# A change to a kernel

A Trainium2 kernel in Tile. Each change is traced through the code before it is run; then its result is given, and at the end why.

## The inputs

From the reference program:

~~~python
D_MODEL = 1024
BATCH = 1
SEQ = 256
DEPTH = 2
N_BRANCH = 4
BRANCH_W = D_MODEL // 4
POOL_WINDOWS = (2, 4, 8, 16)
POOL_GW = BRANCH_W // len(POOL_WINDOWS)
CONV_W = 3
DA_HEADS = 4
DA_HEAD_DIM = BRANCH_W // (2 * DA_HEADS)
DA_V_DIM = 2 * DA_HEAD_DIM
ROPE_THETA = 10000.0
Q_BLOCK = 128
SG_CHUNK = 128
SG_GROUPS = 4
SG_GW = BRANCH_W // SG_GROUPS
N_GROUPS = 4
EXPERTS_PER_GROUP = 4
N_EXPERTS = N_GROUPS * EXPERTS_PER_GROUP
TOP_K = 2
EXPERT_HIDDEN = 256
IN_COLS = BRANCH_W + 3 * BRANCH_W + 3 * BRANCH_W + 2 * BRANCH_W + N_BRANCH * D_MODEL
LN_EPS = 1e-5
NEG_INF = -1e30
DEEPNORM_ALPHA = (2 * DEPTH) ** 0.25
DEEPNORM_BETA = (8 * DEPTH) ** -0.25
kernel_name = 'hybrid_gated_pool_conv_diffattn_sgmlp_hmoe'
_drawn_inputs = setup_inputs
def setup_inputs(seed: int = 0) -> dict:
    key = jax.random.key(seed)
    ks = jax.random.split(key, 32)
    f32 = jnp.float32
    L = DEPTH
    def nrm(k, shape, scale):
        return jax.random.normal(k, shape, f32) * scale
    return {
        'x': nrm(ks[0], (BATCH, SEQ, D_MODEL), 1.0),
        'w_in': nrm(ks[1], (L, D_MODEL, IN_COLS), D_MODEL ** -0.5),
        'pool_w': nrm(ks[2], (L, len(POOL_WINDOWS), POOL_GW, POOL_GW), POOL_GW ** -0.5),
        'pool_scale': 1.0 + nrm(ks[3], (L, BRANCH_W), 0.02),
        'conv_w': nrm(ks[4], (L, CONV_W, BRANCH_W), CONV_W ** -0.5),
        'lam_q1': nrm(ks[5], (L, DA_HEAD_DIM), 0.1),
        'lam_k1': nrm(ks[6], (L, DA_HEAD_DIM), 0.1),
        'lam_q2': nrm(ks[7], (L, DA_HEAD_DIM), 0.1),
        'lam_k2': nrm(ks[8], (L, DA_HEAD_DIM), 0.1),
        'subln_g': 1.0 + nrm(ks[9], (L, DA_V_DIM), 0.02),
        'sg_ln_g': 1.0 + nrm(ks[10], (L, BRANCH_W), 0.02),
        'sg_ln_b': nrm(ks[11], (L, BRANCH_W), 0.02),
        'sg_w': nrm(ks[12], (L, SG_GROUPS, SG_CHUNK, SG_CHUNK), SG_CHUNK ** -0.5),
        'sg_b': 1.0 + nrm(ks[13], (L, SG_GROUPS, SG_CHUNK), 0.02),
        'w_branch': nrm(ks[14], (L, N_BRANCH, BRANCH_W, D_MODEL), BRANCH_W ** -0.5),
        'w_o': nrm(ks[15], (L, D_MODEL, D_MODEL), D_MODEL ** -0.5 * DEEPNORM_BETA),
        'ln1_g': 1.0 + nrm(ks[16], (L, D_MODEL), 0.02),
        'ln1_b': nrm(ks[17], (L, D_MODEL), 0.02),
        'w_rg': nrm(ks[18], (L, D_MODEL, N_GROUPS), D_MODEL ** -0.5),
        'b_rg': nrm(ks[19], (L, N_GROUPS), 0.01),
        'w_re': nrm(ks[20], (L, N_GROUPS, D_MODEL, EXPERTS_PER_GROUP), D_MODEL ** -0.5),
        'b_re': nrm(ks[21], (L, N_GROUPS, EXPERTS_PER_GROUP), 0.01),
        'w_gate': nrm(ks[22], (L, N_EXPERTS, D_MODEL, EXPERT_HIDDEN), D_MODEL ** -0.5),
        'w_up': nrm(ks[23], (L, N_EXPERTS, D_MODEL, EXPERT_HIDDEN), D_MODEL ** -0.5),
        'w_down': nrm(ks[24], (L, N_EXPERTS, EXPERT_HIDDEN, D_MODEL), EXPERT_HIDDEN ** -0.5 * DEEPNORM_BETA),
        'ln2_g': 1.0 + nrm(ks[25], (L, D_MODEL), 0.02),
        'ln2_b': nrm(ks[26], (L, D_MODEL), 0.02),
    }
def setup_inputs(seed=0):
    import zlib
    import numpy as np
    out = dict(_drawn_inputs(seed))
    spreads = {}
    factors = {'pool_scale': 8.0,
     'lam_q1': 3.562,
     'lam_k1': 3.184,
     'lam_q2': 3.397,
     'lam_k2': 6.155,
     'subln_g': 7.321,
     'sg_ln_g': 31.405,
     'sg_ln_b': 29.984,
     'sg_b': 21.436,
     'b_rg': 6.313,
     'b_re': 25.624}
    for name, (base, spread) in spreads.items():
        noise = np.random.default_rng([zlib.crc32(name.encode()), seed]).standard_normal(out[name].shape)
        drawn = base * np.exp(spread * noise) if base else spread * noise
        out[name] = __import__('jax').numpy.asarray(drawn.astype(out[name].dtype))
    for name, factor in factors.items():
        out[name] = (out[name] * factor).astype(out[name].dtype)
    return out
~~~

## The kernel

This version passes the check below. Parts that the changes do not touch are left out, as marked.

~~~python
import math
from contextlib import ExitStack, nullcontext
import numpy as np
import concourse.bass as bass
import concourse.tile as tile
from concourse import mybir
from concourse._compat import with_exitstack
F32 = mybir.dt.float32
F32R = mybir.dt.float32r
BF16 = mybir.dt.bfloat16
I32 = mybir.dt.int32
AF = mybir.ActivationFunctionType
OP = mybir.AluOpType
AX = mybir.AxisListType
L = 2
S = 256
D = 1024
P = 128
KD = D // P
ALPHA = (2 * L) ** 0.25
EPS = 1e-5
# ... lines 22 to 28 stand in the diff
NP = NE // 2
CYCLE = RAW + SPL
FIRST = CYCLE + 3
WARM = 10
FIRST_E = 33
C_COS, C_SIN, C_RC, C_IOTA, C_ODD, C_ID, C_REV, C_15 = 0, 256, 512, 544, 800, 802, 930, 934
C_N = 950
W_PS, W_CW, W_SB, W_R, W_WS, W_PW, W_G1, W_B1 = 0, 2, 8, 12, 172, 684, 940, 948
W_N = 956
# ... lines 38 to 44 stand in the diff
            if bi % 2 == 0:
                n.append(("b", br, {0: 1, 3: 2}[br], half))
    n += [("o", kh, half) for kh in range(2) for half in range(2)]
    n += [("g", e, kh) if kh < 2 else ("d", e) for e in range(NE) for kh in range(3)]
    return n
@with_exitstack
def trunk(ctx: ExitStack, tc: tile.TileContext, x, xT, wu, rows, brow, lnp, cst, ut, out):
    nc = tc.nc
    V, A, G, T = nc.vector, nc.scalar, nc.gpsimd, nc.tensor
# ... lines 54 to 56 left out
    raw_p = ctx.enter_context(tc.tile_pool(name="raw", bufs=RAW))
    sp_p = ctx.enter_context(tc.tile_pool(name="sp", bufs=SPL))
    mp = ctx.enter_context(tc.tile_pool(name="mp", bufs=1))
    big = ctx.enter_context(tc.tile_pool(name="big", bufs=1))
    sm = ctx.enter_context(tc.tile_pool(name="sm", bufs=2))
# ... lines 62 to 65 left out
    def nm(s):
        uid[0] += 1
        return f"{s}{uid[0]}"
    def f32(ap):
        return ap.bitcast(F32)
    def split(src, hi, lo, eng=V):
        A.copy(hi, src)
        eng.tensor_tensor(lo, src, f32(hi), op=OP.subtract)
    def psum():
        return ps_mm.tile([P, 512], F32, tag="mm", name=nm("mm"))
    def psumd():
        return ps_dn.tile([P, 512], F32, tag="dn", name=nm("dn"))
    def psum2():
        return [psumd(), psumd()]
    def psums():
        return ps_sm.tile([P, 512], F32, tag="sm", name=nm("ps"))
    class Unit:
        def __init__(self, l, i, pieces=1, raw=None):
            self.raw = raw if raw is not None else raw_p.tile([P, 2048], F32, tag="raw", name=nm("raw"))
            for q in range(pieces):
# ... lines 86 to 105 stand in the diff
            hi, lo = self.half(q)
            return [(hi[:, i * w:(i + 1) * w], lo[:, i * w:(i + 1) * w]) for i in range(k)]
    def begin():
        xr = raw_p.tile([P, 2048], F32, tag="raw", name=nm("xr"))
        thi = big.tile([P, KD, S], F32R, tag="thi", name=nm("thi"))
        tlo = big.tile([P, KD, S], F32R, tag="tlo", name=nm("tlo"))
        u = Unit(0, 0, 0)
        for q in range(4):
            c = slice(q * 512, (q + 1) * 512)
            k = slice(q * 2, q * 2 + 2)
            nc.sync.dma_start(xr[:, c], xT[:, c])
            nc.sync.dma_start(u.raw[:, c], wu[0][:, c])
            split(xr[:, c].rearrange("p (k t) -> p k t", t=S), thi[:, k, :], tlo[:, k, :])
            u.quarter(q)
        return u, thi, tlo
    warm = mp.tile([P, 512], BF16, tag="T16b", name="warm")
    G.memset(warm, 0.0)
    pw_ = psumd()
    for _ in range(WARM):
        T.matmul(pw_, warm[:, :P], warm, start=True, stop=True)
    u_, *first = begin()
    early = [u_, Unit(0, 1, 2), Unit(0, 2), Unit(0, 3)]
    cs = cp.tile([P, C_N], F32, name="cs")
    utb = cp.tile([P, 2, P], BF16, name="utb")
    with tc.issue_after(early[3].load.ins):
        nc.sync.dma_start(cs, cst)
        nc.sync.dma_start(utb, ut)
    oneb = cp.tile([P, P], BF16, name="oneb")
    G.memset(oneb, 1.0)
    onef = cp.tile([P, P], F32, name="onef")
    G.memset(onef, 1.0)
    cos = cs[:, C_COS:C_COS + 256]
    sin = cs[:, C_SIN:C_SIN + 256]
    rc = cs[:, C_RC:C_RC + 32].rearrange("p (j t) -> p j t", j=2)
    iota = cs[:, C_IOTA:C_IOTA + 256]
    ident = cs[:, C_ID:C_ID + 128]
# ... lines 142 to 145 left out
    G.tensor_copy(identb, ident)
    maskb = utb[:, 1, :]
    idr = cp.tile([P, P], F32R, name="idr")
    G.tensor_copy(idr, ident)
    def rstd_of(var, n, tag):
        v = sm.tile([P, n], F32, tag=tag + "v", name=nm("v"))
        V.tensor_scalar(v, var, EPS, None, op0=OP.add)
# ... lines 153 to 156 left out
        for _ in range(3):
# ... lines 158 to 167 left out
    def three(ps, pairs, first=True, last=True):
        n = len(pairs) * 3
        i = 0
        for ah, al, bh, bl in pairs:
            for a, b in ((ah, bh), (al, bh), (ah, bl)):
                T.matmul(ps, a, b, start=(first and i == 0), stop=(last and i == n - 1))
                i += 1
    def stats(src, tag, w):
        st = sm.tile([P, len(src), 6], F32, tag=tag + "st", name=nm("st"))
        for i, s_ in enumerate(src):
# ... lines 178 to 183 left out
    HS = [slice(0, 512), slice(512, 1024)]
    def load_norm(l, i):
        r = []
        for j in range(2):
            r.append(mp.tile([P, D], F32, tag="gate", bufs=2, name=nm("lnp")))
            nc.sync.dma_start(r[j], lnp[l, i + j].partition_broadcast(P))
        return r
    def tr4(src, t, half, ks=range(4)):
# ... lines 192 to 195 left out
    def row_to_channels(src, dst, t, half, ks=range(4)):
        A.copy(dst[:, half * 4 + ks[0]:half * 4 + ks[-1] + 1, t * P:(t + 1) * P], tr4(src, t, half, ks))
    def row_to_parts(src, hi, lo, t, half):
        d = (slice(None), slice(half * 4, half * 4 + 4), slice(t * P, (t + 1) * P))
        split(tr4(src, t, half), hi[d], lo[d])
    class Norm:
# ... lines 202 to 216 left out
        def all(self):
            for _ in range(3):
# ... lines 219 to 222 left out
        def scale(self, xs, g, src):
            return V.scalar_tensor_tensor(xs, src, self.mv[:, 0:1], g, op0=OP.subtract, op1=OP.mult)
        def shift(self, xs, b):
            return V.scalar_tensor_tensor(xs, xs, self.y[:, 0:1], b, op0=OP.mult, op1=OP.add)
    class Router:
# ... lines 228 to 231 left out
        def first(self, s_, src, w):
# ... lines 233 to 247 left out
        def choose(self):
# ... lines 249 to 254 left out
            self.m, o = yield from self.first("1", self.l5, 5)
# ... lines 256 to 262 left out
            self.m2, self.o2 = yield from self.first("2", e2, 4)
# ... lines 264 to 273 left out
        def gate(self):
# ... lines 275 to 277 left out
            A.activation(ge, self.l5[:, 0, :], AF.Exp, bias=ngm, accum_out=gsum)
            d = self.new("d", [4])
            V.tensor_tensor(d, self.m2, self.m[:, 1:], op=OP.subtract)
# ... lines 281 to 286 left out
            A.activation(ed, dm, AF.Exp)
# ... lines 288 to 302 left out
            V.tensor_tensor(self.gh[:, :, 1], self.g16, f32(self.gh[:, :, 0]), op=OP.subtract)
            yield
    def step(gen, n=1):
        for _ in range(n):
# ... lines 307 to 319 left out
    def expert_act(ps, gate, si=None):
        si = si or act_tile()
        A.activation(si, ps[:, 0:256], AF.Silu)
        V.scalar_tensor_tensor(si, ps[:, 256:512], gate, si, op0=OP.mult, op1=OP.mult)
        return si
    def parts_of(ps, yy=None):
        yy = parts_tile() if yy is None else yy
        split(ps, yy[:, 0], yy[:, 1])
        return yy
    def tail(l, x_in, mhi, mlo, rw, wg, sw, unit, last):
        tks = [slice(0, P), slice(P, 2 * P)]
# ... lines 331 to 334 left out
        xh = big.tile([P, 2, D], F32R, tag="thi", name=nm("xh"))
        xl = big.tile([P, 2, D], F32R, tag="tlo", name=nm("xl"))
        po = [[psum(), psum()] for _ in range(2)]
        wo = {}
        for kh in range(2):
            for half in range(2):
                u = unit()
                wo[kh, half] = u.views(0, 2) + u.views(1, 2)
        feed = [(e, j) for p in range(NP + 1) for e, j in
                ([(2 * p + i, j) for j in range(2) for i in range(2)] if p < NP else [])
                + ([(2 * p - 2 + i, 2) for i in range(2)] if p else [])]
        at = {f_: i for i, f_ in enumerate(feed)}
        us = []
        limit = len(feed) + (0 if last else 4)
        def look(n):
            while len(us) < min(n, limit):
                i = len(us)
                if i >= len(feed):
                    us.append(Unit(l + 1, i - len(feed)))
                else:
                    if i == 8:
                        two.append(mp.tile([P, 4096], F32, tag="T16a", name=nm("w2")))
                    if i in (8, 9):
                        r = two[0][:, (i - 8) * 2048:(i - 7) * 2048]
                    elif i == 10:
                        r = big.tile([P, 2048], F32, tag="acc", name=nm("w1"))
                    else:
                        r = None if (i if i < 8 else i - FIRST) % CYCLE in range(RAW) else sp_p.tile([P, 2048], F32, tag="sp", name=nm("wr"))
                    us.append(Unit(l, FIRST_E + 3 * feed[i][0] + feed[i][1], raw=r))
        two = []
        def raw(e, j):
            i = at[e, j]
            look(min(i + FIRST, FIRST + 8) if i < 11 else i + CYCLE)
            return us[i].raw
        def out_part(t, kh, half):
            three(po[t][half], [(mhi[:, 4 * kh + k, tks[t]], mlo[:, 4 * kh + k, tks[t]], *wo[kh, half][k]) for k in range(4)],
                  first=(kh == 0), last=(kh == 1))
        quarter = {}
        def out_quarter(t, half, q):
            c = slice(q * 256, (q + 1) * 256)
            quarter[q] = (po[t][half] if q == 0 else psumd())[:, :256]
            three(quarter[q], [(mhi[:, 4 * kh + k, tks[t]], mlo[:, 4 * kh + k, tks[t]], wo[kh, half][k][0][:, c], wo[kh, half][k][1][:, c])
                                      for kh in range(2) for k in range(4)])
        def res(t, half, st, qs=(0, 1)):
            c = slice(half * 512 + qs[0] * 256, half * 512 + qs[-1] * 256 + 256)
            ps = po[t][half] if len(qs) == 2 else quarter[qs[0]]
            V.scalar_tensor_tensor(x1[:, t, c], x1[:, t, c], ALPHA, ps, op0=OP.mult, op1=OP.add)
            for q in qs:
                V.bn_stats(st[:, 2 * half + q, :], x1[:, t, half * 512 + q * 256:half * 512 + (q + 1) * 256])
        def parts(t, half, n_):
            xs = x1[:, t, HS[half]]
            A.activation(xs, xs, AF.Identity, bias=n_.nmr, scale=n_.y)
            split(xs, xh[:, t, HS[half]], xl[:, t, HS[half]], G)
        def logits(lg, t, ks):
            for k in ks:
                T.matmul(lg, rT[:, k, tks[t]], wg[:, k, 0:20], start=(k == 0), stop=(k == KD - 1))
        Q = [mp.tile([P, NE, CAP], F32R, tag="qk", bufs=2, name=nm("Q")) for _ in range(2)]
# ... lines 392 to 405 left out
        def gather(c, k, t):
            if xg[c] is None:
                xg[c] = mp.tile([P, KD, 512], F32, tag="T16b" if c == 0 else "T16a", name=nm("xg"))
            if t == 0:
                pgs[k] = psumd() if c or k in (4, 6) else psums() if k == 5 else psum()
            for i, xx in enumerate((xh, xl)):
                T.matmul(pgs[k], xx[:, t, k * P:(k + 1) * P], Q[t][:, 8 * c:8 * c + 8, :].rearrange("p e s -> p (e s)"),
                         start=(t == 0 and i == 0), stop=(t == 1 and i == 1))
        def gathered(c, k):
            g_, b_ = rw[:, W_G1 + k:W_G1 + k + 1], rw[:, W_B1 + k:W_B1 + k + 1]
            if k % 2 == 0:
                A.activation(xg[c][:, k, :], pgs[k], AF.Identity, bias=b_, scale=g_)
# ... lines 418 to 420 left out
        def keep_warm(q, n, ps):
            for _ in range(n):
                T.matmul(ps, idr, q[:, 0:8, :].rearrange("p e s -> p (e s)"), start=True, stop=True)
        with manual():
# ... lines 425 to 438 left out
            parts(0, 0, n0)
            parts(0, 1, n0)
# ... lines 441 to 443 left out
            step(c0, 2)
# ... lines 445 to 466 left out
            step(c1, 2)
            n1.offset()
            parts(1, 0, n1)
            parts(1, 1, n1)
# ... lines 471 to 487 left out
            key = sm.tile([P, 16], F32, tag="key", name=nm("key"))
# ... lines 489 to 491 left out
            def slot_gates():
# ... lines 493 to 497 left out
                for j in range(2):
                    r = slice(j * CAP, (j + 1) * CAP)
                    V.tensor_reduce(gs[r, :], gp[r, :, 2 * j:2 * j + 2], axis=AX.X, op=OP.add)
            def counts():
# ... lines 502 to 504 left out
                V.scalar_tensor_tensor(key, cn, 16.0, down15, op0=OP.mult, op1=OP.add)
                V.max(top[:, 0:8], key)
# ... lines 507 to 510 left out
            def spare(i, base, q, gt):
                oh = sm.tile([P, 16], F32, tag="oh", name=nm("oh"))
                V.tensor_scalar(oh, key, top[:, i:i + 1], None, op0=OP.is_equal)
                for t in range(2):
                    sg = sm.tile([P, 2], F32, tag="osg", name=nm("osg"))
                    for j, v in enumerate((rts[t].s16, rts[t].g16)):
# ... lines 517 to 521 left out
            def fetch(i, ww, wd):
                eu = nc.values_load(ei[0:1, i:i + 1], engines=(mybir.EngineType.SP,), min_val=l * NU + FIRST_E,
                                    max_val=l * NU + FIRST_E + 45)
                for j, w in enumerate((ww[:, 0:2048], ww[:, 2048:4096], wd)):
                    nc.sync.dma_start(w, wu[bass.ds(eu + j, 1)].rearrange("a p c -> p (a c)"))
            def gu(p, kh, ps):
                w = [raw(2 * p + j, kh) for j in range(2)]
                for k in range(4):
                    for j in range(2):
                        c = (p % 4) * P + j * CAP
                        T.matmul(ps[j * CAP:(j + 1) * CAP, :], xg[p // 4][:, 4 * kh + k, c:c + CAP],
                                 w[j][:, k * 512:(k + 1) * 512], start=(kh == 0 and k == 0), stop=(kh == 1 and k == 3))
            def down(p, aT, pd, halves=(0, 1)):
                w = [raw(2 * p + j, 2) for j in range(2)]
                for half in halves:
                    for k in range(2):
                        for j in range(2):
                            c = slice(j * CAP, (j + 1) * CAP)
                            T.matmul(pd[half][c, :], aT[:, k, c], w[j][:, k * 1024 + half * 512:k * 1024 + (half + 1) * 512],
                                     start=(k == 0), stop=(k == 1))
            def scatter(p, qt, yy, halves=(0, 1), ts=(0, 1)):
                for half in halves:
                    for t in ts:
                        for i in range(2):
                            T.matmul(acc[t][half], qt[:, tks[t]], yy[half][:, i], start=(p == 0 and i == 0), stop=(p == NP - 1 and i == 1))
            def residual_parts(t):
                hl = big.tile([P, 2, D], F32R, tag="acc", name=nm("hl"))
                A.mul(hl[:, 0], x1[:, t, :], ALPHA)
                V.scalar_tensor_tensor(hl[:, 1], x1[:, t, :], ALPHA, f32(hl[:, 0]), op0=OP.mult, op1=OP.subtract)
                return hl
            def residual_mm(t, hl):
                for half in range(2):
                    for i in range(2):
                        T.matmul(acc[t][half], idr, hl[:, i, HS[half]], start=False, stop=False)
            def start(p):
                ps = psums()
                gu(p, 0, ps)
                return ps
            def turn(p, si, qt=None, aT=None, tp=None):
                tp = psums() if tp is None else tp
                for t in range(2):
                    T.transpose(tp[:, tks[t]], f32(Q[t][:, 2 * p:2 * p + 2, :].rearrange("p e s -> p (e s)")), ident)
# ... lines 564 to 566 left out
                A.copy(aT, tp[:, S:].rearrange("p (j q) -> p j q", j=2))
                qt = qt or slots_tile()
                A.copy(qt, tp[:, :S])
                return qt, aT
            def end(p, ps, si=None):
                gu(p, 1, ps)
                return expert_act(ps, gs[:, p:p + 1], si)
# ... lines 574 to 577 left out
            ps = start(0)
            gu(0, 1, ps)
            slot_gates()
            si = expert_act(ps, gs[:, 0:1])
# ... lines 582 to 588 left out
            todo = None
            more = {1: (0, 1, 2, 3), 2: (4, 5, 6, 7)}
            def pair(p, si, todo, ps=None):
                ps = ps or start(p + 1)
                qt, aT = turn(p, si)
                if todo:
                    scatter(*todo)
                si = end(p + 1, ps)
# ... lines 597 to 601 left out
            si, todo = pair(0, si, None)
            acc = [[psum(), psum()] for _ in range(2)]
            for p in range(1, 4):
                si, todo = pair(p, si, todo)
# ... lines 606 to 608 left out
            oo = big.tile([P, 1040], F32, tag="tlo", name=nm("oo"))
# ... lines 610 to 613 left out
            wd = big.tile([P, 2048], F32, tag="thi", name=nm("od"))
        with tc.If(most > 16 * CAP + 15):
            fetch(0, ww, wd)
        with manual():
            hl = residual_parts(0)
            si, todo = pair(4, si, todo)
            residual_mm(0, hl)
            hl = residual_parts(1)
            si, todo = pair(5, si, todo)
            residual_mm(1, hl)
            gb2 = big.tile([P, 2, D], F32, tag="acc", name=nm("lnp"))
            nc.sync.dma_start(gb2, lnp[l, 2:4].partition_broadcast(P))
            ps = start(7)
            scatter(*todo)
        look(limit)
        qt, si7, yy = slots_tile(), act_tile(), [parts_tile() for _ in range(2)]
        qt7, aT7 = slots_tile(), acts_tile()
        todo = 6, qt, yy
        def turn6():
            return turn(6, si, qt=qt)[1]
        def end6():
            end(7, ps, si7)
        def out6(aT, half):
            pd = {half: psumd()}
            down(6, aT, pd, (half,))
            parts_of(pd[half], yy[half])
# ... lines 640 to 656 stand in the diff
            y = mp.tile([P, 2, D], F32, tag="T16a", name=nm("y"))
# ... lines 658 to 668 stand in the diff
            def done(t, half):
                if last:
                    nc.sync.dma_start(out[t * P:(t + 1) * P, HS[half]], y[:, t, HS[half]])
                else:
                    row_to_parts(y, nhi, nlo, t, half)
            def scale(n_, t, half):
                n_.scale(y[:, t, HS[half]], gb2[:, 0, HS[half]], acc[t][half])
            def shift(n_, t, half):
# ... lines 677 to 687 left out
            if last:
                sq = sm.tile([P, 6], F32, tag="sq", name=nm("sq"))
                mv = sq[:, 4:6]
                for half in range(2):
                    A.activation(y[:, 1, HS[half]], acc[1][half], AF.Identity, accum_out=sq[:, half:half + 1])
# ... lines 693 to 696 left out
                for half in range(2):
                    A.activation(y[:, 1, HS[half]], acc[1][half], AF.Square, bias=nmu, accum_out=sq[:, 2 + half:3 + half])
                scale(n0, 0, 0)
                for half in range(2):
                    ys = y[:, 1, HS[half]]
                    A.activation(ys, acc[1][half], AF.Identity, bias=nmu)
                    G.tensor_tensor(ys, ys, gb2[:, 0, HS[half]], op=OP.mult)
# ... lines 704 to 707 left out
                A.mul(ys, ys, n0.y)
# ... lines 709 to 712 left out
                done(0, 1)
                G.tensor_tensor(ys, ys, gb2[:, 1, HS[0]], op=OP.add)
                n1.newton()
                n1.newton()
                shift(n1, 1, 0)
                done(1, 0)
                shift(n1, 1, 1)
                done(0, 0)
                done(1, 1)
# ... lines 722 to 731 stand in the diff
        return None if last else (x2d, nhi, nlo, us[len(feed):])
    def overflow(topi, counts, spare, fetch, ww, wd, oo, q, gt, x1, acc, pair):
        tks = [slice(0, P), slice(P, 2 * P)]
        rows4 = [slice(j * MORE, (j + 1) * MORE) for j in range(4)]
        xs = oo[:, 0:256].rearrange("p (k s) -> p k s", k=KD)
        xt = oo[:, 256:512]
        su = oo[:, 512:576]
        si = oo[:, 576:704]
        aT = oo[:, 704:768].rearrange("p (k s) -> p k s", k=2)
        yq = sp_p.tile([P, 1280], F32R, tag="sp", name=nm("yq"))
        yo = yq[:, 0:1024].rearrange("p (i b c) -> p i b c", i=2, b=2)
        qt = yq[:, 1024:1280]
        def chunk(i, base, pair=None):
# ... lines 745 to 750 left out
            A.copy(xt, pg)
            if pair:
                at = pair[0]()
            tp = psumd()[:, :S]
            for t in range(2):
                T.transpose(tp[:, tks[t]], q[t], ident)
            V.tensor_copy(qt, tp)
            tp = psumd()[:, :S]
            for h in range(2):
                T.transpose(tp[:, tks[h]], xt[:, tks[h]], ident)
            A.copy(xs.rearrange("p (j h) s -> p h j s", h=2), tp.rearrange("p (h j s) -> p h j s", h=2, j=4))
            gp = psumd()[:, :1]
            for t in range(2):
                T.matmul(gp, q[t], gt[:, t:t + 1], start=(t == 0), stop=(t == 1))
            g_ = sm.tile([P, 1], F32, tag="og", name=nm("og"))
# ... lines 766 to 772 stand in the diff
            for k in range(KD):
                for j in range(4):
                    T.matmul(ps[rows4[j]], xs[:, k, :], wv[:, k, j], start=(k == 0), stop=(k == KD - 1))
            A.activation(su, ps[:, 0, :], AF.Silu)
            V.scalar_tensor_tensor(si.rearrange("p (b c) -> p b c", b=2), ps[:, 1:2, :].to_broadcast([P, 2, 64]), g_[:, 0:1],
# ... lines 778 to 783 stand in the diff
                r = slice(b * 64, b * 64 + 64)
                A.copy(aT[r], tp[r].rearrange("p (k b s) -> p b k s", k=2, b=2)[:, b])
            if pair:
                pair[3]()
            pd = psumd()[:, :256]
            for k in range(2):
                for j in range(4):
                    T.matmul(pd[rows4[j], :], aT[:, k, :], wd[:, k * 1024 + j * 256:k * 1024 + (j + 1) * 256],
                             start=(k == 0), stop=(k == 1))
            for b in range(2):
                A.mul(yo[:, 0, b], pd, odd[:, b:b + 1])
                V.scalar_tensor_tensor(yo[:, 1, b], pd, odd[:, b:b + 1], f32(yo[:, 0, b]), op0=OP.mult, op1=OP.subtract)
            if pair:
                pair[4]()
            for t in range(2):
                for half in range(2):
                    r = slice(half * 64, half * 64 + 64)
                    for i_ in range(2):
                        T.matmul(acc[t][half], qt[r, tks[t]], yo[r, i_].rearrange("p b c -> p (b c)"), start=False, stop=False)
# ... lines 803 to 816 left out
                    experts(i + 1)
        with tc.If(counts[0] > 16 * CAP + 15) as c:
            with manual():
                chunk(0, CAP, pair)
            with tc.If(counts[1] > 16 * CAP + 15):
                past(counts[0], 0, CAP + MORE)
                experts(1)
        with c.Else(), manual():
# ... lines 825 to 831 stand in the diff
        nxt_u = [0]
        def unit():
            i = nxt_u[0]
            nxt_u[0] += 1
            if i < len(early):
                return early[i]
            return Unit(l, i)
        lam_init = 0.8 - 0.6 * math.exp(-0.3 * l)
        tks = [slice(0, P), slice(P, 2 * P)]
        merged = big.tile([P, 2, D], F32, tag="acc", name=nm("acc"))
        mhi = mlo = None
        us = [unit() for _ in range(2)]
        rw = big.tile([P, W_N], F32, tag="rw", name=nm("rw"))
        bc = big.tile([P, B_N], F32, tag="bc", name=nm("bc"))
        with tc.issue_after(early[3].load.ins) if l == 0 else nullcontext():
            nc.sync.dma_start(rw, rows[l])
            nc.sync.dma_start(bc, brow[l].partition_broadcast(P))
        misc = big.tile([P, 2048], F32, tag="xtok", name=nm("misc"))
# ... lines 850 to 873 stand in the diff
        V.tensor_tensor(wg[:, :, 20:40], wr, rw[:, W_B1:W_B1 + 8, None].to_broadcast([P, KD, 20]), op=OP.mult)
        wsum = sm.tile([P, 40], F32, tag="wsum", name=nm("wsum"))
        V.tensor_reduce(wsum, wg.rearrange("p k c -> p c k"), axis=AX.X, op=OP.add)
        pw = psums()[:, :40]
        T.matmul(pw, onef, wsum, start=True, stop=True)
        sw = sm.tile([P, 40], F32, tag="sw", name=nm("sw"))
        V.tensor_copy(sw[:, 0:20], pw[:, 0:20])
        V.tensor_tensor(sw[:, 20:40], pw[:, 20:40], bc[:, B_R:B_R + 20], op=OP.add)
        def proj_ch():
            u = unit()
            res = [psum()[:, :S] for _ in range(2)]
            for q in range(2):
                for j in range(2):
                    c = slice(j * P, (j + 1) * P)
                    three(res[j], [(w[0][:, c], w[1][:, c], thi[:, 4 * q + k, :], tlo[:, 4 * q + k, :])
                                   for k, w in enumerate(u.views(q, 4))], first=(q == 0), last=(q == 1))
# ... lines 890 to 901 left out
        for name in ("q", "k"):
# ... lines 903 to 910 left out
            rot.append(src)
        qr, kr = rot
        A.mul(gsub, bc[:, B_SUB:B_SUB + 256], 1.0 - lam_init)
        def get_lam(after):
# ... lines 915 to 921 left out
            with tc.issue_after(after.ins):
                A.activation(le, ls, AF.Exp)
            lam = sm.tile([P, 1], F32, tag="lm", name=nm("lm"))
            V.tensor_tensor(lam, le[:, 0:1], le[:, 1:2], op=OP.subtract)
# ... lines 926 to 928 left out
        for t in range(2):
            nk = (t + 1) * P
            po = psums()[:, :256]
            for hp in range(2):
                ss = [b.rearrange("p (h k) -> p h k", h=2)[:, :, :nk] for b in psum2()]
                for h in range(2):
                    for m in range(2):
                        r0 = (hp * 2 + m) * 32
                        T.matmul(ss[m][:, h, :], qr[r0:r0 + 32, h, tks[t]], kr[r0:r0 + 32, h, :nk],
# ... lines 938 to 948 left out
                for m in range(2):
                    for h in range(2):
                        ex = A.activation(sc[:, m, h, :], ss[m][:, h, :], AF.Exp, bias=mx[:, m, h:h + 1], scale=SCALE,
# ... lines 952 to 956 left out
                for h in range(2):
                    V.tensor_scalar(sc[:, 1, h, :], sc[:, 1, h, :], den[:, 1, h:h + 1], None, op0=OP.mult)
                    V.scalar_tensor_tensor(sc[:, 0, h, :], sc[:, 0, h, :], den[:, 0, h:h + 1], sc[:, 1, h, :],
                                           op0=OP.mult, op1=OP.subtract)
                tp = psums().rearrange("p (h k) -> p h k", h=2)[:, :, :nk]
                for h in range(2):
                    for kt in range(t + 1):
                        T.transpose(tp[:, h, tks[kt]], sc[:, 0, h, tks[kt]], ident)
                aT = mp.tile([P, 2, 256], F32, tag="aT", bufs=2, name=nm("aT"))[:, :, :nk]
                A.copy(aT, tp)
                for h in range(2):
                    hd = hp + 2 * h
                    for kt in range(t + 1):
                        T.matmul(po[:, hd * 64:(hd + 1) * 64], aT[:, h, tks[kt]], vt[:, kt, hd * 64:(hd + 1) * 64],
                                 start=(kt == 0), stop=(kt == t))
            sq = mp.tile([P, 256], F32, tag="yc", bufs=2, name=nm("sq"))
            A.activation(sq, po, AF.Square, scale=0.125)
# ... lines 974 to 977 left out
            for h in range(4):
                c = slice(h * 64, (h + 1) * 64)
# ... lines 980 to 983 left out
            split(tp[:, :256].rearrange("p (j q) -> p j q", j=2), yh[2][:, :, tks[t]], yl[2][:, :, tks[t]])
# ... lines 985 to 988 left out
        G.memset(ap_[:, :, :PADW], 0.0)
        for j in range(2):
            A.copy(ap_[:, j, PADW:], res[j])
        s2 = ct()
        G.memset(s2[:, :, 0:1], 0.0)
        V.tensor_tensor(s2[:, :, 1:], ap_[:, :, 1:], ap_[:, :, :W1 - 1], op=OP.add)
        s4 = ct()
        G.memset(s4[:, :, 0:2], 0.0)
# ... lines 997 to 1002 left out
        for j, r, sums in ((0, slice(64, 128), s4), (0, slice(0, 64), s2), (1, slice(0, 64), s8), (1, slice(64, 128), s16)):
            V.tensor_tensor(dd[r, j, :16], sums[r, j, PADW:PADW + 16], rc[r, j, :], op=OP.mult)
            V.tensor_scalar(dd[r, j, 16:], sums[r, j, PADW + 16:], rc[r, j, 15:16], None, op0=OP.mult)
        V.tensor_tensor(dd, dd, ap_[:, :, PADW:], op=OP.subtract)
# ... lines 1007 to 1010 left out
        for j in range(2):
            A.mul(dq[:, j, :], pp[:, j, :], rw[:, W_PS + j:W_PS + j + 1])
        split(dq, yh[0], yl[0])
# ... lines 1014 to 1016 left out
        for j in range(2):
            A.copy(gbt[:, j, :], res[j])
        res = proj_ch()
        for j in range(2):
            A.copy(gct[:, j, :], res[j])
        res = proj_ch()
        z = ct()
        G.memset(z[:, :, 0:2], 0.0)
        for j in range(2):
            V.tensor_tensor(z[:, j, 2:2 + S], res[j], gct[:, j, :], op=OP.mult)
        for j in range(2):
            w = [rw[:, W_CW + 3 * j + i:W_CW + 3 * j + i + 1] for i in range(3)]
            A.mul(gct[:, j, :], z[:, j, 0:S], w[0])
            for i in (1, 2):
                V.scalar_tensor_tensor(gct[:, j, :], z[:, j, i:i + S], w[i], gct[:, j, :], op0=OP.mult, op1=OP.add)
        V.tensor_tensor(gct, gct, gbt, op=OP.mult)
        split(gct, yh[1], yl[1])
        wsm = rw[:, W_WS:W_WS + 512].rearrange("p (g t) -> p g t", g=4)
        G.affine_select(wsm, wsm, pattern=[[0, 4], [1, P]], base=0, channel_multiplier=-1,
                        compare_op=OP.is_ge, fill=0.0)
        for t in range(2):
            vv = uv[:, t, 256:]
            mv, rs = stats([vv], "sgl", 256)
            vn = mp.tile([P, 256], F32, tag="yc", bufs=2, name=nm("vn"))
            V.scalar_tensor_tensor(vn, vv, mv[:, 0:1], bc[:, B_SG:B_SG + 256], op0=OP.subtract, op1=OP.mult)
# ... lines 1042 to 1044 left out
            for g in range(4):
                c = slice(g * 64, (g + 1) * 64)
                T.matmul(pg[:, c], wsm[:, g, :], vn[:, c], start=True, stop=True)
            for g in range(4):
                c = slice(g * 64, (g + 1) * 64)
                V.scalar_tensor_tensor(yd[:, c], pg[:, c], rw[:, W_SB + g:W_SB + g + 1], uv[:, t, c],
# ... lines 1051 to 1054 left out
            split(tp[:, :256].rearrange("p (j q) -> p j q", j=2), yh[3][:, :, tks[t]], yl[3][:, :, tks[t]])
        for half in range(2):
            wb = None
            for bi, br in enumerate((0, 1, 3, 2)):
                g_ = mp.tile([P, 2, 512], F32, tag="gate", bufs=2, name=nm("gate"))
                pg = [psum(), psum()]
                for kh in range(2):
                    u = unit()
                    for q in range(2):
                        k0 = kh * 4 + q * 2
                        for t in range(2):
                            three(pg[t], [(thi[:, k0 + k, tks[t]], tlo[:, k0 + k, tks[t]], *w) for k, w in enumerate(u.views(q, 2))],
                                  first=(k0 == 0), last=(k0 == 6))
                for t in range(2):
                    A.activation(g_[:, t, :], pg[t], AF.Sigmoid)
                if bi % 2 == 0:
                    wb = unit()
                pb = psum2()
                for t in range(2):
                    three(pb[t], [(yh[br][:, k, tks[t]], yl[br][:, k, tks[t]], *w) for k, w in enumerate(wb.views(bi % 2, 2))])
# ... lines 1075 to 1082 left out
            for t in range(2):
# ... lines 1084 to 1086 left out
                d = (slice(None), slice(half * 4, half * 4 + 4), tks[t])
                split(tp.rearrange("p (k c) -> p k c", k=4), mhi[d], mlo[d])
        return tail(l, x_in, mhi, mlo, rw, wg, sw, unit, last)
    xt, (thi, tlo) = x, first
    for l in range(L):
        r = layer(l, xt, thi, tlo, l == L - 1, early)
        if r is not None:
            xt, thi, tlo, early = r
def constants():
    c = np.zeros((P, C_N), np.float32)
    half = 16
# ... lines 1098 to 1112 left out
        c[:, C_ODD + b] = np.arange(P) // MORE % 2 == b
    c[:, C_ID:C_ID + 128] = np.eye(P)
    c[:, C_REV:C_REV + 4] = [4, 3, 2, 1]
    c[:, C_15:C_15 + 16] = 15 - np.arange(16)
    u = np.zeros((P, 2, P), np.float32)
    u[:, 0] = i[:, None] < i[None, :]
    u[:, 1] = np.where(i[:, None] >= i[None, :], 0.0, -1e30)
# ... lines 1120 to 1126 stand in the diff
    I = {k: np.asarray(v) for k, v in inputs.items()}
    f = np.float32
    def kt(w):
        k = w.shape[0] // P
        return w.reshape(k, P, w.shape[1]).transpose(1, 0, 2).reshape(P, 2048)
# ... lines 1132 to 1138 stand in the diff
                w = I["w_in"][l][n[3] * 512:(n[3] + 1) * 512, c0:c0 + 512]
            elif n[0] == "b":
                units[l * NU + i] = np.concatenate(
                    [I["w_branch"][l, b][:, n[3] * 512:(n[3] + 1) * 512].reshape(2, P, 512).transpose(1, 0, 2).reshape(P, 1024)
                     for b in n[1:3]], axis=1)
                continue
            elif n[0] == "o":
                w = I["w_o"][l][n[1] * 512:(n[1] + 1) * 512, n[2] * 512:(n[2] + 1) * 512]
            elif n[0] == "g":
                r = slice(n[2] * 512, (n[2] + 1) * 512)
                w = np.concatenate([I["w_gate"][l, n[1]][r], I["w_up"][l, n[1]][r]], axis=1)
            else:
                w = I["w_down"][l, n[1]]
# ... lines 1152 to 1155 left out
    for l in range(L):
        rows[l, :, W_PS:W_PS + 2] = I["pool_scale"][l].reshape(2, P).T
        for j in range(2):
            rows[l, :, W_CW + 3 * j:W_CW + 3 * j + 3] = I["conv_w"][l][:, j * P:(j + 1) * P].T
            for q in range(2):
                rows[l, q * 64:(q + 1) * 64, W_PW + j * P + q * 64:W_PW + j * P + (q + 1) * 64] = I["pool_w"][l, 2 * j + q]
        rows[l, :, W_SB:W_SB + 4] = I["sg_b"][l].T
        wr = np.concatenate([I["w_rg"][l], I["w_re"][l].transpose(1, 0, 2).reshape(D, 16)], axis=1)
        rows[l, :, W_R:W_R + 160] = wr.reshape(KD, P, 20).transpose(1, 0, 2).reshape(P, 160)
        rows[l, :, W_G1:W_G1 + 8] = I["ln1_g"][l].reshape(KD, P).T
        rows[l, :, W_B1:W_B1 + 8] = I["ln1_b"][l].reshape(KD, P).T
        rows[l, :, W_WS:W_WS + 512] = I["sg_w"][l].transpose(2, 0, 1).reshape(P, 512)
        brow[l, B_SUB:B_SUB + 256] = np.tile(I["subln_g"][l], 4)
        brow[l, B_SG:B_SG + 256] = I["sg_ln_g"][l]
        brow[l, B_SBB:B_SBB + 256] = I["sg_ln_b"][l]
        brow[l, B_R:B_R + 4] = I["b_rg"][l]
        brow[l, B_R + 4:B_R + 20] = I["b_re"][l].reshape(16)
        for i, n in enumerate(("lam_q1", "lam_k1", "lam_q2", "lam_k2")):
            brow[l, B_LAM + 32 * i:B_LAM + 32 * (i + 1)] = I[n][l]
        for i, n in enumerate(("ln1_g", "ln1_b", "ln2_g", "ln2_b")):
            lnp[l, i] = I[n][l]
    x = I["x"][0]
    cst, ut = constants()
    arrs = {
        "x": x.reshape(2, P, D).transpose(1, 0, 2),
# ... lines 1181 to 1187 stand in the diff
        arrays[f"in_{name}_dram"] = a
        args.append(nc.dram_tensor(f"in_{name}_dram", a.shape, mybir.dt.from_np(a.dtype), kind="ExternalInput").ap())
    args.append(nc.dram_tensor("out_0_dram", (S, D), F32, kind="ExternalOutput").ap())
    with tile.TileContext(nc, schedule_with_timeline_sim=True) as tc:
        trunk(tc, *args)
    r = run_bass_kernel_spmd(nc, [arrays], core_ids=[0])
    return r.results[0]["out_0_dram"].reshape(1, S, D)
~~~

## The check

Each version is built for the chip and then run in the instruction-level simulator with its race detector on. The run must end, and the outputs must be finite and agree with the reference within bounds. A version can fail by a data race, a semaphore race, a deadlock, NaN or inf, wrong values, a read of memory that it has not written, or a refusal by the build. The simulator fills memory that was never written with NaN and refuses most reads of bytes that still belong to an earlier tile. Tile gives a tile its slot at its first write; tiles of one tag take their slots in the order in which the code first writes them, while other ready work may be reordered; a deadlock over slots is found when the kernel is built.

## Change 1, to the kernel above

~~~diff
--- before.py
+++ after.py
@@ -22,7 +22,7 @@
 NU = 81
 SCALE = 32 ** -0.5
 RAW = 4
-SPL = 8
+SPL = 10
 CAP = 64
 MORE = 32
 NE = 16
@@ -38,7 +38,7 @@
 B_SUB, B_SG, B_SBB, B_R, B_LAM = 0, 256, 512, 768, 788
 B_N = 916
 def unit_names():
-    n = [("p", c) for c in ("u", "vv", "v", "q", "k", "pool", "gb", "gc", "h")]
+    n = [("uv", 0), ("uv", 1)] + [("p", c) for c in ("v", "q", "k", "pool", "gb", "gc", "h")]
     for half in range(2):
         for bi, br in enumerate((0, 1, 3, 2)):
             n += [("t", br, half, 0), ("t", br, half, 1)]
@@ -86,20 +86,23 @@
                 c = slice(q * 2048 // pieces, (q + 1) * 2048 // pieces)
                 self.load = nc.sync.dma_start(self.raw[:, c], wu[l * NU + i][:, c])
             self.parts = {}
-            self.pool = (0, 1) if l > 0 and i < 3 else (1,) if 3 <= i < 9 else ()
         def quarter(self, q):
             if q % 2 == 0:
                 hl = sp_p.tile([P, 2, 1024], F32R, tag="sp", name=nm("sp"))
                 self.parts[q // 2] = (hl[:, 0], hl[:, 1])
             c = slice(q % 2 * 512, q % 2 * 512 + 512)
             split(self.raw[:, q * 512:(q + 1) * 512], *(h[:, c] for h in self.parts[q // 2]))
-        def half(self, q, eng=None):
+        def high(self, q):
+            hl = sp_p.tile([P, 2, 1024], F32R, tag="sp", name=nm("sp"))
+            self.parts[q] = (hl[:, 0], hl[:, 1])
+            A.copy(hl[:, 0], self.raw[:, q * 1024:(q + 1) * 1024])
+        def low(self, q):
+            hi, lo = self.parts[q]
+            V.tensor_tensor(lo, self.raw[:, q * 1024:(q + 1) * 1024], f32(hi), op=OP.subtract)
+        def half(self, q):
             if q not in self.parts:
-                eng = eng or (G if q in self.pool else V)
-                hl = sp_p.tile([P, 2, 1024], F32R, tag="sp", name=nm("sp"))
-                hi, lo = hl[:, 0], hl[:, 1]
-                split(self.raw[:, q * 1024:(q + 1) * 1024], hi, lo, eng)
-                self.parts[q] = (hi, lo)
+                self.high(q)
+                self.low(q)
             return self.parts[q]
         def views(self, q, k):
             w = 1024 // k
@@ -640,17 +643,25 @@
         def turn7():
             scatter(*todo, (1,), (0,))
             turn(7, si7, qt7, aT7, psumd())
+        def ahead(step):
+            for what, i, q in () if last else (
+                    (("high", 0, 0), ("low", 0, 0)), (("high", 0, 1), ("low", 0, 1)), (("high", 1, 0), ("low", 1, 0)),
+                    (("high", 1, 1), ("low", 1, 1), ("high", 2, 0)), (("low", 2, 0), ("high", 2, 1)), (("low", 2, 1),))[step]:
+                getattr(us[len(feed) + i], what)(q)
         overflow(topi, (most, rest), spare, fetch, ww, wd, oo, fq, fg, x1, acc,
-                 (turn6, end6, out6, lambda: scatter(*todo, (0,)), turn7))
+                 (turn6, end6, out6, lambda: scatter(*todo, (0,)), turn7, ahead))
         with manual():
             if last:
                 A.activation(gs[:, 0:1], gs[:, 0:1], AF.Square)
             pd = [psumd(), psumd()]
+            ahead(3)
             down(7, aT7, pd)
             yl_ = big.tile([P, 2, 2, 512], F32R, tag="xtok", name=nm("yl"))
             yy = []
             for half in range(2):
                 yy.append(parts_of(pd[half], yl_[:, half]))
+                if half == 0:
+                    ahead(4)
             scatter(*todo, (1,), (1,))
             for t in range(2):
                 scatter(7, qt7, yy, (0, 1), (t,))
@@ -658,11 +669,6 @@
             if not last:
                 nhi = big.tile([P, KD, S], F32R, tag="thi", name=nm("nhi"))
                 nlo = big.tile([P, KD, S], F32R, tag="tlo", name=nm("nlo"))
-            def split_next(n):
-                for i in n if not last else ():
-                    for q in range(2):
-                        us[len(feed) + i].half(q, G)
-            split_next((0, 1))
             if not last:
                 keep_warm(Q[0], 18, psumd())
             st = [sm.tile([P, 2, 6], F32, tag=f"lnst{t}", name=nm("st")) for t in range(2)]
@@ -722,10 +728,11 @@
             else:
                 norm2(0)
                 for half in range(2):
+                    done(0, half)
+                for half in range(2):
                     V.bn_stats(st[1][:, half, :], acc[1][half])
-                    done(0, half)
-                split_next((2, 3))
                 norm2(1)
+                ahead(5)
                 for half in range(2):
                     done(1, half)
                 nc.sync.dma_start(x2d, y)
@@ -766,7 +773,9 @@
             V.tensor_copy(g_, gp)
             if pair:
                 pair[1]()
+                pair[5](0)
                 pair[2](at, 0)
+                pair[5](1)
             bank = psumd()
             ps = bank[:, :P].rearrange("p (g c) -> p g c", g=2)
             wv = ww.rearrange("p (k g j c) -> p k j g c", k=KD, g=2, j=4)
@@ -778,6 +787,7 @@
                                    su[:, None, :].to_broadcast([P, 2, 64]), op0=OP.mult, op1=OP.mult)
             if pair:
                 pair[2](at, 1)
+                pair[5](2)
             tp = bank[:, P:2 * P]
             T.transpose(tp, si, ident)
             for b in range(2):
@@ -825,7 +835,9 @@
             at = pair[0]()
             pair[1]()
             for half in range(2):
+                pair[5](half)
                 pair[2](at, half)
+            pair[5](2)
             pair[3]()
             pair[4]()
     def layer(l, x_in, thi, tlo, last, early):
@@ -850,24 +862,26 @@
         uv = misc[:, 0:1024].rearrange("p (t c) -> p t c", t=2)
         vt = misc[:, 1024:1536].rearrange("p (t c) -> p t c", t=2)
         gsub = misc[:, 1536:1792]
+        us.append(unit())
         ps = {}
-        for i, q, t in [(i, q, t) for i in range(2) for q in range(4) for t in range(2)] if l == 0 else \
-                [(i, q, t) for t in range(2) for i in range(2) for q in range(4)]:
-            if q == 0:
-                ps[i, t] = psum()[:, :256]
-            w = us[i].views(q // 2, 4)[q % 2 * 2:q % 2 * 2 + 2]
-            three(ps[i, t], [(thi[:, 2 * q + k, tks[t]], tlo[:, 2 * q + k, tks[t]], *w[k]) for k in range(2)],
-                  first=(q == 0), last=(q == 3))
-            if q == 3:
-                A.activation(uv[:, t, i * 256:(i + 1) * 256], ps[i, t], AF.Gelu_apprx_tanh)
-        u = unit()
-        pv = [psum()[:, :256] for _ in range(2)]
-        for q in range(2):
-            for t in range(2):
-                three(pv[t], [(thi[:, 4 * q + k, tks[t]], tlo[:, 4 * q + k, tks[t]], *w) for k, w in enumerate(u.views(q, 4))],
+        order = [(i, q, t) for i in range(2) for q in range(4) for t in range(2)] + [(2, q, t) for q in range(2) for t in range(2)]
+        if l > 0:
+            order.sort(key=lambda x: x[2])
+        for i, q, t in order:
+            if i < 2:
+                if (i, q) == (0, 0):
+                    ps[t] = psum()
+                k = 4 * i + q
+                three(ps[t], [(thi[:, k, tks[t]], tlo[:, k, tks[t]], *us[i].views(q // 2, 2)[q % 2])], first=(k == 0), last=(k == 7))
+                if k == 7:
+                    A.activation(uv[:, t, :], ps[t], AF.Gelu_apprx_tanh)
+            else:
+                if q == 0:
+                    ps[t] = psum()[:, :256]
+                three(ps[t], [(thi[:, 4 * q + k, tks[t]], tlo[:, 4 * q + k, tks[t]], *w) for k, w in enumerate(us[2].views(q, 4))],
                       first=(q == 0), last=(q == 1))
-        for t in range(2):
-            A.copy(vt[:, t, :], pv[t])
+                if q == 1:
+                    A.copy(vt[:, t, :], ps[t])
         wr = rw[:, W_R:W_R + 160].rearrange("p (k c) -> p k c", k=KD)
         wg = big.tile([P, KD, 40], F32, tag="wg", name=nm("wg"))
         V.tensor_tensor(wg[:, :, 0:20], wr, rw[:, W_G1:W_G1 + 8, None].to_broadcast([P, KD, 20]), op=OP.mult)
@@ -1120,7 +1134,7 @@
     import ml_dtypes
     u = u.astype(ml_dtypes.bfloat16)
     return c, u
-COLS = {"pool": 0, "gb": 256, "gc": 512, "h": 768, "q": 1024, "k": 1280, "v": 1536, "u": 1792, "vv": 2048}
+COLS = {"pool": 0, "gb": 256, "gc": 512, "h": 768, "q": 1024, "k": 1280, "v": 1536, "u": 1792}
 def kernel(**inputs):
     import concourse.bacc as bacc
     from concourse.bass_utils import run_bass_kernel_spmd
@@ -1132,7 +1146,9 @@
     units = np.empty((L * NU, P, 2048), f)
     for l in range(L):
         for i, n in enumerate(unit_names()):
-            if n[0] == "p":
+            if n[0] == "uv":
+                w = I["w_in"][l][n[1] * 512:(n[1] + 1) * 512, COLS["u"]:COLS["u"] + 512]
+            elif n[0] == "p":
                 w = I["w_in"][l][:, COLS[n[1]]:COLS[n[1]] + 256]
             elif n[0] == "t":
                 c0 = 2304 + n[1] * D + n[2] * 512
@@ -1181,7 +1197,7 @@
         "xT": x.T.reshape(KD, P, S).transpose(1, 0, 2).reshape(P, 2048),
         "wu": units, "rows": rows, "brow": brow, "lnp": lnp, "cst": cst, "ut": ut,
     }
-    nc = bacc.Bacc("TRN2", target_bir_lowering=False, num_devices=1)
+    nc = bacc.Bacc("TRN2", target_bir_lowering=False, num_devices=1, dynamic_dma_scratch_size=1024)
     arrays, args = {}, []
     for name, a in arrs.items():
         a = np.ascontiguousarray(a)
~~~

### Trace

1. Hunks in order.
- `SPL` 8→10: two more `sp` slots of 8192 B per partition; `CYCLE` 12→14, `FIRST` 15→17.
- `unit_names`: `u`, `vv` become `("uv",0)`, `("uv",1)`; still 9 leading units, so `NU` and `FIRST_E` hold.
- `Unit`: `self.pool` goes; `half` becomes `high` (ScalarE, takes an `sp` tile) plus `low` (VectorE).
- `ahead(step)`: pre-splits units 0–2 of the next layer.
- `ahead(3)`, `ahead(4)` around `down(7…)`.
- `split_next` removed.
- Norm tail: `done(0, half)` moves before `bn_stats`; `ahead(5)` added.
- `chunk`: `pair[5](0)`, `(1)`, `(2)`, inside `tc.If`.
- Else branch: the same three calls.
- `layer`: one 512-wide `mm` bank per `t` for uv; v merged into the loop.
- Host: `COLS`, uv unit layout, `dynamic_dma_scratch_size=1024`.

2. Do both branches write what later code reads? `ahead(0..2)` is traced twice, first in the If body through `chunk(0, CAP, pair)`, then in the Else. Each `high` runs `hl = sp_p.tile(...)` and `self.parts[q] = (hl[:, 0], hl[:, 1])`. For l=0 the If body creates:
- step 0: A (unit 0, q0), both parts written.
- step 1: B (unit 0, q1).
- step 2: C (unit 1, q0).

The Else creates A', B', C', fresh tiles, and overwrites the same dictionary keys. `high` has no `if q not in self.parts` guard. After the block, `parts` names A', B', C' only. The older pair tiles show the contrast: `qt, si7, yy`, `qt7, aT7` are created before `overflow` and handed to both branches, so one tile is written on either path. The new tiles are allocated per branch.

3. Who reads them? In layer 1, `us[0].views(0, 2)` calls `half(0)`, finds the key present and returns A'. Trip (i=0,q=0,t=0) runs matmuls on `A'` hi and lo columns 0:512. On the Else path A' was written by `A.copy` and `V.tensor_tensor`. On the If path nothing executes a write under the name A'; the data went to A. Unless A' lands on A's address and is counted as the same owner, those bytes belong to another tile: A, `yq`, or an expert raw unit from `sp`. A, B and C have no reader outside their own branch, so their slots release early, and `yq` is taken from the same tag before the `If`. Whether Tile places the two branches' tiles on equal slots, the Trainium skill does not say. Even on equal addresses the tile identity differs, and the simulator refuses bytes that belong to an earlier tile.

4. Which branch runs in layer 0? The condition is `counts[0] > 16 * CAP + 15`, that is 1039. `key = cn*16 + down15`, so it holds when the fullest expert has 65 or more tokens. The mean load is 256×2/16 = 32.
- Router logits from normalised rows times `D**-0.5` weights have spread about 1.
- `b_re` has spread 0.256 and `b_rg` 0.063.
- The biases alone move a within-group pick probability from 0.5 to about 0.65–0.7, giving about 64×0.68 ≈ 44 tokens.
- The rows, however, share a large common component. The sg branch is u × (mix + `sg_b`), with `sg_b` ≈ 21, `sg_ln_g` ≈ 31, and u a gelu of mean about 0.28. The mix term of size about 31×sqrt(t/128) is token-specific; the `sg_b` term has common part 0.28×21 ≈ 6 against an rms near 20.
- After the gates (mean 0.5) and `w_o` scaled by 0.5, this branch outweighs `ALPHA`·x, so about 0.25–0.3 of each row's rms is shared by all tokens.
- That adds a fixed offset of spread about 0.28 to every logit. A group probability can reach 0.35–0.4 (90–100 tokens), and with a favoured expert at 0.7 the count is 63–70.

The fullest of 16 experts therefore sits near or just above 65. The kernel moves pair 6 and 7 work into `chunk` to overlap it, which fits an overflow path taken on these inputs. The branch is data-dependent and cannot be settled exactly; the If path is somewhat more likely.

5. `ahead(3..5)` run outside the block. Step 3 does `high`/`low` for (1,1) and `high` (2,0); step 4 `low` (2,0), `high` (2,1); step 5 `low` (2,1). Every `low` follows its `high`. `us[len(feed)+i]` exists because `look(limit)` precedes `overflow`. With `last` the tuple is empty. Unit 3 is split lazily by `half` in layer 1. These keys are written once, under the names later read.

6. Slot count in `sp`: do the early splits starve? `look(limit)` makes feed entries up to 47 and four `raw` units. For i ≥ 11 the rule is `(i-17) % 14 in range(4)`, raw for i = 17–20, 31–34, 45–47. Entries 35–44 take `sp`, ten slots. Feed order ends: 38–41 gu of pair 6... counting 4 for p=0 and 6 for each of p=1..7 gives 46, so pair 7 gu sits at 40–43, pair 6 down at 44–45, pair 7 down at 46–47. At the `If`, `start(7)` has consumed kh0 (40, 41). Still held in `sp`: 42, 43, 44, plus `yq` and the si/yy/qt tiles, whose pools are in lines left out. A', B', C' come after `end6` reads 42 and 43. Three held plus `yq` plus six splits is at most ten. Raw slots: 45, 46, 47 are held until `out6` and `down(7)`, so next-layer unit 0 gets the fourth slot, while unit 1 needs slot 45 to free.

7. Does unit 1's load arrive for `ahead(2)`? Step 2 reads `us[49].raw`, whose DMA was traced before the `If` and waits on a `raw` slot. Entry 45 is read by `down(6…)` inside the block, so its slot frees only inside or after the block. An If block is scheduled as a discrete unit, so that load cannot be interleaved with it. Checking the ring: raw users in order are 31–34, 45, 46, 47, 48, 49. Entries 45, 46, 47, 48 fill four slots; 49 needs the release of 45, which is (expert 13, down), read by `out6` in the block. The block reads 49 at `pair[5](2)`. Load 49 is outside and must precede the block; it needs a slot that only the block frees. Entries 46, 47 free at `down(7)` after the block; 48 is read in the block. No slot is available, so the cycle closes. In the passing version the rule `(i-15)%12` also overcommitted raw, but the first readers, `split_next`, came after the block.

8. Layer loop: `k = 4*i+q`, unit rows 512·i + 128·q, columns 1792–2303 are u then vv, matching `uv[:, t, :]`. `first` at k=0 and `last` at k=7 on a whole bank. `ps[t]` is replaced only after its gelu. Values agree.

9. Space: 16384 B more against 15360 B released from the scratch; the total cannot be formed. No printed DMA uses GpSimd.

10. Weighing: step 7 gives a slot cycle independent of data, found at build, ahead of the foreign-tile read of steps 3–4, which needs the If path. The forecast is a deadlock at build, with the stale read second.

Verdict before the run: it deadlocks (chance of passing: 12 in 100).

### Result

The version deadlocked.

~~~text
DeadlockException: Deadlock detected!
Tile raw491_2754 (needed by I-2755, InstDMACopy from kernel.py::87) is waiting for a slot of tag 'raw' of pool 'raw' (bufs=4); all of that tag's slots are held by raw480_2699, raw481_2701, raw486_2725, raw487_2727.
If the tiles on a line above must be live at the same time, raise bufs= for their tag or give some of them another tag.
  line 1207, in kernel: with tile.TileContext(nc, schedule_with_timeline_sim=True) as tc:
~~~

## Trying a fix

Step 7: raw480, raw481, raw486 and raw487 are entries 45 to 48; raw491 is entry 49, layer 1's unit 1. Entries 45 to 47 should take `sp`, where slots free before the block. Steps 2 and 3's per-branch `high` tiles are also made common.

~~~diff
--- before.py
+++ after.py
@@ -93,8 +93,11 @@
             c = slice(q % 2 * 512, q % 2 * 512 + 512)
             split(self.raw[:, q * 512:(q + 1) * 512], *(h[:, c] for h in self.parts[q // 2]))
+        def room(self, q):
+            if q not in self.parts:
+                hl = sp_p.tile([P, 2, 1024], F32R, tag="sp", name=nm("sp"))
+                self.parts[q] = (hl[:, 0], hl[:, 1])
         def high(self, q):
-            hl = sp_p.tile([P, 2, 1024], F32R, tag="sp", name=nm("sp"))
-            self.parts[q] = (hl[:, 0], hl[:, 1])
-            A.copy(hl[:, 0], self.raw[:, q * 1024:(q + 1) * 1024])
+            self.room(q)
+            A.copy(self.parts[q][0], self.raw[:, q * 1024:(q + 1) * 1024])
         def low(self, q):
             hi, lo = self.parts[q]
@@ -363,5 +366,5 @@
                         r = big.tile([P, 2048], F32, tag="acc", name=nm("w1"))
                     else:
-                        r = None if (i if i < 8 else i - FIRST) % CYCLE in range(RAW) else sp_p.tile([P, 2048], F32, tag="sp", name=nm("wr"))
+                        r = None if i < len(feed) - 3 and (i if i < 8 else i - FIRST) % CYCLE in range(RAW) else sp_p.tile([P, 2048], F32, tag="sp", name=nm("wr"))
                     us.append(Unit(l, FIRST_E + 3 * feed[i][0] + feed[i][1], raw=r))
         two = []
@@ -644,4 +647,6 @@
             scatter(*todo, (1,), (0,))
             turn(7, si7, qt7, aT7, psumd())
+        for i, q in () if last else ((0, 0), (0, 1), (1, 0)):
+            us[len(feed) + i].room(q)
         def ahead(step):
             for what, i, q in () if last else (
~~~

Entries 48 to 51 now follow 31 to 34 in `raw`, all read before the block. In `sp`, entries 42 to 47 hold six slots at the block; `yq` and three split tiles make exactly ten. Both branches write the same three tiles. The risks are that exact count, a release order in left-out lines, and the space total of step 9, which the deadlock may have hidden. Chance of passing: 73 in 100.

The patched version was refused by the build.

~~~text
AssertionError: incompatible tile allocation for sp507_2817 in control-flow merge
  line 1212, in kernel: with tile.TileContext(nc, schedule_with_timeline_sim=True) as tc:
~~~

### A second try, on top of the first

The first fault is gone: the slot deadlock no longer shows and scheduling went on to the control-flow merge. The first try's patch fell short. `sp507` is, by its name prefix and place, one of the three tiles that `room` makes before `overflow`. Its first write still came inside the branches, and a tile gets its slot there. In the If body `V.tensor_copy(qt, tp)` writes `yq`, also of tag `sp`, before `pair[5](0)`; the Else body never writes `yq`. The tile therefore likely took a different slot in each branch, and the merge refuses that. The repair can fix the slots before the block splits. A one-column copy into each of the three tiles, ahead of `overflow`, does so; both branches then overwrite it with the same value, and the splitting stays in the block.

~~~diff
--- before.py
+++ after.py
@@ -648,5 +648,7 @@
             turn(7, si7, qt7, aT7, psumd())
         for i, q in () if last else ((0, 0), (0, 1), (1, 0)):
-            us[len(feed) + i].room(q)
+            u = us[len(feed) + i]
+            u.room(q)
+            A.copy(u.parts[q][0][:, 0:1], u.raw[:, q * 1024:q * 1024 + 1])
         def ahead(step):
             for what, i, q in () if last else (
~~~

The three tiles own their slots before the block, so both branches agree on them. Entries 42 to 47 and these three hold nine of ten slots, and `yq` takes the tenth in the If body. The copies read units 0 and 1, whose loads wait only on reads before the block. Risks left are that exact count, the space total that no run has yet confirmed, and a later fault in numbers or races. Chance of passing: 77 in 100.

The patched version passed the check.

The pass confirms that entries 45 to 47 fit in `sp` and that tiles with a slot before `overflow` merge cleanly; the patched version was not run on a chip. The patch cures the deadlock and keeps the splitting in the block. In return ScalarE makes three more one-column copies ahead of the block, and these wait for the loads of units 0 and 1. That `yq` moved `sp507` remains likely. Giving `sp` tiles to some next-layer units at `Unit(l + 1, i - len(feed))` is another place, untested here.

## Why change 1 failed

The rule that decides the deadlock is the builder's: a `tc.If` body is scheduled as one unit, so a load outside it whose data the body reads cannot wait for a slot that only the body frees. Before the change entries 48 to 50 took the slots of 39 to 41, read before the block. Only 51 waited for entry 42, which the block reads, and `split_next` read 51 after the block.

The second refusal came with the first try, which gave both branches the same split tiles. A tile first written in both branches must get the same slot in each, or the merge refuses it. A first write ahead of the block fixes that slot. The failing version made separate tiles per branch, and its build stopped before any such merge was reported.

The failing version's build stopped at the deadlock, so no program of it exists.

On a chip. The build stops while the instructions are being ordered, so no program exists and nothing reaches a chip.

The trace in hindsight. Step 7 decided it, with the right cause.

Step 6 has false statements, none affecting the outcome. "`look(limit)` makes feed entries up to 47 and four `raw` units": `raw()` calls `look(i + CYCLE)`, and `down(5)` at i=38 already asks for 52, the limit, so `look(limit)` creates nothing. "38–41 gu of pair 6": those entries are 34–37; 38–39 are pair 5 down. It also counts `yq` among the tiles held in `sp` at the `If`, where `yq` has no slot yet.

Step 3 says that `yq` is taken before the `If`: that holds for its `tile()` call only, since its first printed write, which gives it a slot, is `V.tensor_copy(qt, tp)` in `chunk`. Step 4 was a guess at the branch taken and stays unsettled, as does the stale read of step 3, since the failing version never ran. Step 6 rested on left-out pool lines. Step 9's space doubt is settled for the patched version, which keeps `SPL` at 10 and the smaller scratch.

To carry over. When a read of a prefetched tile moves into a `tc.If` body, or a constant such as `SPL` shifts which entries use a tag, list the tiles of that tag live at the block's entry. Each tile loaded outside and read inside needs a slot that is free before the block. A tile that either branch may write for a later reader should be one tile that gets the same slot in both branches. A first write before the block is one way to make sure of that; it is not always needed, since `si7` and `yy` are first written inside the branches and the patched version passes.
